# A change to a kernel

A Trainium2 kernel in raw Bass for eight cores. Each change is traced through the code before it is run; then its result is given, and at the end why.

## The reference

~~~python
import jax, jax.numpy as jnp
from jax import lax
import numpy as np
D_MODEL = 2048
BATCH = 4
SEQ = 8192
DEPTH = 4
HEAD_DIM = 64
D_MIX = D_MODEL
D_ATTN = D_MIX // 2
D_GMLP = D_MIX - D_ATTN
N_Q_HEADS = D_ATTN // HEAD_DIM
N_KV_HEADS = 4
N_GMLP_HEADS = D_GMLP // HEAD_DIM
WINDOW = 128
CHUNK = 128
RMS_EPS = 1e-6
D_KV = N_KV_HEADS * HEAD_DIM
D_IN = D_ATTN + 2 * D_KV + D_ATTN + 3 * D_GMLP
kernel_name = "hybrid_swa_sink_gmlp_parallel_heads"
def _rmsnorm(x, g):
    xf = x.astype(jnp.float32)
    y = xf * lax.rsqrt(jnp.mean(xf * xf, axis=-1, keepdims=True) + RMS_EPS)
    return (y * g.astype(jnp.float32)).astype(x.dtype)
def _alibi_slopes(n):
    return jnp.asarray(2.0 ** (-8.0 * np.arange(1, n + 1) / n), dtype=jnp.float32)
def _band(t, nb):
    B, S, H, D = t.shape
    tb = t.reshape(B, nb, WINDOW, H, D)
    prev = jnp.pad(tb, ((0, 0), (1, 0), (0, 0), (0, 0), (0, 0)))[:, :-1]
    return jnp.concatenate([prev, tb], axis=2)
def _swa_gqa_sinks(q, k, v, sinks, slopes):
    B, S, Hq, Dh = q.shape
    Hkv = k.shape[2]
    G = Hq // Hkv
    nb = S // WINDOW
    qb = q.reshape(B, nb, WINDOW, Hkv, G, Dh)
    kb = _band(k, nb)
    vb = _band(v, nb)
    scores = jnp.einsum('bnqhgd,bnkhd->bnhgqk', qb, kb).astype(jnp.float32) * (Dh ** -0.5)
    qpos = jnp.arange(WINDOW)[:, None] + WINDOW
    kpos = jnp.arange(2 * WINDOW)[None, :]
    dist = qpos - kpos
    in_window = (dist >= 0) & (dist < WINDOW)
    not_pad = (jnp.arange(nb)[:, None] > 0) | (kpos >= WINDOW)
    mask = in_window[None] & not_pad[:, None, :]
    sl = slopes.reshape(Hkv, G)
    alibi = -sl[:, :, None, None] * dist.astype(jnp.float32)[None, None]
    scores = jnp.where(mask[None, :, None, None], scores + alibi[None, None], -jnp.inf)
    sink = sinks.astype(jnp.float32).reshape(Hkv, G)[None, None, :, :, None, None]
    m = jnp.maximum(jnp.max(scores, axis=-1, keepdims=True), sink)
    p = jnp.exp(scores - m)
    p = p / (jnp.sum(p, axis=-1, keepdims=True) + jnp.exp(sink - m))
    out = jnp.einsum('bnhgqk,bnkhd->bnqhgd', p.astype(v.dtype), vb)
    return out.reshape(B, S, Hq * Dh)
def _chunked_sgu(u, v, w_s, b_s):
    B, S, H, C = v.shape
    nc = S // CHUNK
    vc = v.reshape(B, nc, CHUNK, H, C)
    w = jnp.tril(w_s)
    mixed = jnp.einsum('hts,bnshc->bnthc', w, vc) + jnp.transpose(b_s)[None, None, :, :, None]
    return u * mixed.reshape(B, S, H, C)
def setup_inputs(seed: int = 0) -> dict:
    key = jax.random.key(seed)
    ks = jax.random.split(key, 9)
    f32 = jnp.float32
    x = jax.random.normal(ks[0], (BATCH, SEQ, D_MODEL), f32)
    norm_g = 1.0 + 0.02 * jax.random.normal(ks[1], (DEPTH, D_MODEL), f32)
    w_in = jax.random.normal(ks[2], (DEPTH, D_MODEL, D_IN), f32) * (D_MODEL ** -0.5)
    q_norm = 1.0 + 0.02 * jax.random.normal(ks[3], (DEPTH, HEAD_DIM), f32)
    k_norm = 1.0 + 0.02 * jax.random.normal(ks[4], (DEPTH, HEAD_DIM), f32)
    sinks = 0.5 * jax.random.normal(ks[5], (DEPTH, N_Q_HEADS), f32)
    w_s = jax.random.normal(ks[6], (DEPTH, N_GMLP_HEADS, CHUNK, CHUNK), f32) * (0.5 * CHUNK ** -0.5)
    b_s = 1.0 + 0.02 * jax.random.normal(ks[7], (DEPTH, N_GMLP_HEADS, CHUNK), f32)
    w_out = jax.random.normal(ks[8], (DEPTH, D_MIX, D_MODEL), f32) * (0.5 * D_MIX ** -0.5)
    return {"x": x, "norm_g": norm_g, "w_in": w_in, "q_norm": q_norm, "k_norm": k_norm,
            "sinks": sinks, "w_s": w_s, "b_s": b_s, "w_out": w_out}
def reference(x, norm_g, w_in, q_norm, k_norm, sinks, w_s, b_s, w_out):
    B, S, _ = x.shape
    slopes = _alibi_slopes(N_Q_HEADS)
    sizes = [D_ATTN, D_KV, D_KV, D_ATTN, D_GMLP, D_GMLP, D_GMLP]
    cuts = [int(c) for c in np.cumsum(sizes)[:-1]]
    for l in range(DEPTH):
        h = _rmsnorm(x, norm_g[l])
        proj = jnp.einsum('bsd,de->bse', h, w_in[l])
        q, k, v, g_a, z_u, z_v, g_b = jnp.split(proj, cuts, axis=-1)
        q = _rmsnorm(q.reshape(B, S, N_Q_HEADS, HEAD_DIM), q_norm[l])
        k = _rmsnorm(k.reshape(B, S, N_KV_HEADS, HEAD_DIM), k_norm[l])
        v = v.reshape(B, S, N_KV_HEADS, HEAD_DIM)
        attn = _swa_gqa_sinks(q, k, v, sinks[l], slopes) * jax.nn.silu(g_a)
        z_u = jax.nn.gelu(z_u, approximate=False).reshape(B, S, N_GMLP_HEADS, HEAD_DIM)
        z_v = jax.nn.gelu(z_v, approximate=False).reshape(B, S, N_GMLP_HEADS, HEAD_DIM)
        sgu = _chunked_sgu(z_u, z_v, w_s[l], b_s[l]).reshape(B, S, D_GMLP) * jax.nn.silu(g_b)
        mix = jnp.concatenate([attn, sgu], axis=-1)
        x = x + jnp.einsum('bse,ed->bsd', mix, w_out[l])
    return x
~~~

## The kernel

This version passes the check below. Parts that the changes do not touch are left out, as marked.

~~~python
import numpy as np
import concourse.bass as bass
import concourse.mybir as mybir
from concourse.bass_utils import run_bass_kernel_spmd
F32 = mybir.dt.float32
BF16 = mybir.dt.bfloat16
AF = mybir.ActivationFunctionType
ALU = mybir.AluOpType
class Buf:
    __slots__ = ("name", "writers", "readers")
    def __init__(self, name):
        self.name = name
        self.writers = {}
        self.readers = {}
class _Op:
    __slots__ = ("eng", "idx", "fn", "deps", "needs_inc", "is_dma", "sem_key", "sem_val", "milestone")
class Sched:
    ENGS = ("pe", "act", "dve", "pool", "sp")
    def __init__(self, nc):
        self.nc = nc
        self.ops = {e: [] for e in self.ENGS}
        self.dma_count = {}
        self.last_dma = {}
    def _record(self, eng, fn, reads, writes, is_dma=False, key=None, waw=True, chain=True):
        op = _Op()
        op.eng = eng
# ... lines 27 to 61 left out
        return op
    def op(self, eng, fn, reads=(), writes=()):
        return self._record(eng, fn, reads, writes)
    def dma(self, fn, reads=(), writes=(), key=None, eng="sp", waw=True, chain=True):
        return self._record(eng, fn, reads, writes, is_dma=True, key=key, waw=waw, chain=chain)
    def emit(self):
# ... lines 68 to 77 left out
        with ExitStack() as st:
            esem = {e: st.enter_context(nc.semaphore("s_" + e)) for e in self.ENGS}
            dsem = {k: st.enter_context(nc.semaphore("d_%s" % str(k))) for k in self.dma_count}
# ... lines 81 to 83 left out
            def gen(ename):
                def body(eng):
                    waited = {}
                    for op in self.ops[ename]:
                        need = {}
                        for d in op.deps:
# ... lines 90 to 93 left out
                            kk = id(s)
                            if waited.get(kk, 0) >= v:
                                continue
                            if kk not in need or need[kk][1] < v:
                                need[kk] = (s, v)
                        for kk, (s, v) in need.items():
                            eng.wait_ge(s, v)
                            waited[kk] = v
                        inst = op.fn(eng)
# ... lines 103 to 106 left out
                    if ename == "sp":
                        for k, cnt in self.dma_count.items():
                            eng.wait_ge(dsem[k], 16 * cnt)
                return body
            for e in self.ENGS:
# ... lines 112 to 114 left out
D = 2048
DIN = 5632
T = 512
NH = 4
EPS = 1e-6
G_ZU, G_ZV, G_GB, G_K, G_V, G_Q, G_GA, G_OS, G_OA = 0, 4, 8, 12, 13, 14, 18, 22, 26
NG = 30
IN_COL = {"q": 0, "k": 1024, "v": 1280, "ga": 1536, "zu": 2560, "zv": 3584, "gb": 4608}
def _host_consts():
    cm = np.zeros((128, 3, 128), np.float32)
# ... lines 125 to 132 left out
    wgt = np.zeros((128, 4, 2, 4, 128), np.float32)
# ... lines 134 to 140 left out
    return cm, wgt.reshape(128, 4096).astype(np.float32)
def layer_tiles(l, depth, nown):
    first = l + 1 if l < depth - 1 else NH
    n = NH + nown - first
    small = (-n) % 4
    big = (n - 3 * small) // 4
    sizes = [4] * big + [3] * small if l == 0 else [3] * small + [4] * big
    out, b = [], first
    for s in sizes:
        out.append((b, s))
        b += s
    return out
def _main(nc, A, DEPTH, NOWN):
    S = Sched(nc)
    MUL, ADD = ALU.mult, ALU.add
    with ExitStack() as st:
        def sb(name, shape, dt):
            return st.enter_context(nc.sbuf_tensor("m_" + name, shape, dt))
        cm = sb("cm", [128, 3, 128], F32)
        idb = sb("idb", [128, 128], BF16)
        ones_bf = sb("ones_bf", [128, 64], BF16)
        esk = sb("esk", [128, DEPTH, 8], F32)
        qkg = sb("qkg", [128, DEPTH], F32)
        kgn = sb("kgn", [128, DEPTH], F32)
        hv = sb("hv", [128, 1], F32)
        gB = sb("gB", [128, D], F32)
        bias = sb("bias", [128, 8, 128], F32)
        wsT = sb("wsT", [128, 16, 128], BF16)
        wgt = sb("wgt", [128, 4096], BF16)
        xs = [sb("xs%d" % i, [128, D], F32) for i in range(2)]
        xr = [sb("xr%d" % i, [128, D], F32) for i in range(4)]
        hb = [sb("hb%d" % i, [128, D], BF16) for i in range(2)]
        hT = sb("hT", [128, 16, T], BF16)
        zu = sb("zu", [128, 8, T], BF16)
        ga = sb("ga", [128, 8, T], BF16)
# ... lines 176 to 180 left out
        wslot = [sb("wslot%d" % i, [128, 4096], BF16) for i in range(4)]
        cst = [sb("cst%d" % i, [128, 2048], F32) for i in range(2)]
        cb = sb("cb", [128, 2048], BF16)
# ... lines 184 to 189 left out
        pp = [st.enter_context(nc.psum_tensor("pp%d" % i, [128, 1024], F32)) for i in range(4)]
        zv = zvq[:, :].rearrange("p (n f) -> p n f", n=4)
        qT = zvq[:, :].rearrange("p (c t) -> p c t", c=8)
        wgt4 = wgt[:, :].rearrange("p (h m n) -> p h m n", h=4, m=2)
        B = Buf
        Bcm, Bidb, Bones, Besk, Bqkg, Bkgn, Bhv, BgB, Bbias, BwsT, Bwgt = [B(n) for n in
            "cm idb ones esk qkg kgn hv gB bias wsT wgt".split()]
        Bxs = [B("xs%d" % i) for i in range(2)]
        Bxr = [B("xr%d" % i) for i in range(4)]
# ... lines 199 to 206 left out
        Bws = [B("ws%d" % i) for i in range(4)]
        Bcst = [B("cst%d" % i) for i in range(2)]
        Bcb = B("cb")
# ... lines 210 to 215 left out
        PB = [B("bank%d" % i) for i in range(8)]
        Bx = [B("x%d" % i) for i in range(NH + NOWN)]
        Bscr = {}
        def bank(b):
            return pp[b // 2][:, (b % 2) * 512:(b % 2) * 512 + 512]
        def bank16(b):
            return bank(b).bitcast(BF16)
        rot = {"b": 0, "ex": 0, "q": 0, "t": 0, "g": 0}
        def nextbank():
            b = rot["b"] % 8
            rot["b"] += 1
            return b
        def nextpair():
            rot["b"] += rot["b"] % 2
            b = rot["b"] % 8
            rot["b"] += 2
            return b
        def turn(key, n=2):
            u = rot[key] % n
            rot[key] += 1
            return u
        def OP(eng, method, reads, writes, **kw):
            S.op(eng, lambda e: getattr(e, method)(**kw), reads=reads, writes=writes)
        def ACT(reads, writes, out, in_, func, **kw):
            OP("act", "activation", reads, writes, out=out, in_=in_, func=func, **kw)
        def TT(eng, reads, writes, out, in0, in1, op):
            OP(eng, "tensor_tensor", reads, writes, out=out, in0=in0, in1=in1, op=op)
        def MM(reads, writes, out, lhsT, rhs, start, stop):
            S.op("pe", lambda e: e.matmul(out, lhsT=lhsT, rhs=rhs, start=start, stop=stop), reads=reads, writes=writes)
        def TR(reads, writes, out, in_, identity):
            S.op("pe", lambda e: e.transpose(out=out, in_=in_, identity=identity), reads=reads, writes=writes)
        def DMA(key, reads, writes, waw=True, eng="sp", chain=True, **kw):
            S.dma(lambda e: e.dma_start(**kw), reads=reads, writes=writes, key=key, waw=waw, eng=eng, chain=chain)
        wq = []
# ... lines 250 to 258 left out
        wst = {"issued": 0, "used": 0}
        first_use = {}
        for i, k in enumerate(wq):
            first_use.setdefault(k, i)
        def permuted(g):
            return G_Q <= g < G_OS
        def load_half(key, l, g, h, ap, buf):
            reads, writes = [], [buf]
            if g >= G_OS:
                n0 = 512 * ((g - G_OS) % 4)
                v = ap.rearrange("p (e n) -> p e n", e=4)
                if g < G_OA:
                    DMA(key, reads, writes, out=v, in_=A["w_out"][l][1024 + 512 * h:1536 + 512 * h, n0:n0 + 512].rearrange(
                        "(e p) n -> p e n", p=128))
                else:
                    for half in range(2):
                        r0 = (8 * h + 4 * half) * 64
                        DMA(key + "h%d" % half, reads, writes, waw=False, out=v[half * 64:half * 64 + 64],
                            in_=A["w_out"][l][r0:r0 + 256, n0:n0 + 512].rearrange("(e d) n -> d e n", d=64))
                return
            v = ap.rearrange("p (kc n) -> p kc n", kc=8)
            rows = A["w_in"][l][1024 * h:1024 * h + 1024, :]
            if permuted(g):
                o0, gg = (IN_COL["ga"], g - G_GA) if g >= G_GA else (IN_COL["q"], g - G_Q)
                jj, g0 = gg // 2, (2 * gg) % 4
                for r in range(2):
                    c0 = o0 + (8 * jj + 4 * r + g0) * 64
                    DMA(key + "h%d" % r, reads, writes, waw=False, out=v[:, :, r * 128:r * 128 + 128],
                        in_=rows[:, c0:c0 + 128].rearrange("(kc p) n -> p kc n", p=128))
                return
            for name, base in (("zu", G_ZU), ("zv", G_ZV), ("gb", G_GB), ("k", G_K), ("v", G_V)):
                if base <= g < base + (1 if name in "kv" else 4):
                    c0 = IN_COL[name] + 256 * (g - base)
            DMA(key, reads, writes, out=v, in_=rows[:, c0:c0 + 256].rearrange("(kc p) n -> p kc n", p=128))
        def cast_half(eng, g, src, dst, wbuf):
            pairs = []
            if permuted(g):
                s5 = src[0].rearrange("p (kc r c d) -> p kc r c d", kc=8, r=2, c=2)
                d5 = dst.rearrange("p (kc c r d) -> p kc c r d", kc=8, r=2, c=2)
                for r in range(2):
                    pairs.append((d5[:, :, :, r, :], s5[:, :, r, :, :]))
            else:
                pairs.append((dst, src[0]))
            for o, i in pairs:
                if eng == "act":
                    ACT([src[1]], [wbuf], out=o, in_=i, func=AF.Copy)
                else:
                    OP(eng, "tensor_copy", [src[1]], [wbuf], out=o, in_=i)
        D0 = 2 + NG
        def slot_of(i):
            return i % 2 if i < D0 else i % 4
        def direct(i):
            return i < D0 and first_use[wq[i]] == i
        f32slot = [wslot[2][:, :].bitcast(F32), wslot[3][:, :].bitcast(F32)]
        dseq = [i for i in range(len(wq)) if direct(i)]
        dpos = {i: p for p, i in enumerate(dseq)}
        dst = {"load": 0, "cast": 0}
        def staging(p, h):
            return (cst[h][:, :], Bcst[h]) if p % 2 == 0 else (f32slot[h], Bws[2 + h])
        def direct_load():
            p = dst["load"]
            if p >= len(dseq):
                return
            dst["load"] += 1
            l, g = wq[dseq[p]]
            for h in range(2):
                load_half("c%d%d" % (p % 2, h), l, g, h, *staging(p, h))
        def direct_cast():
            p = dst["cast"]
            if p >= len(dseq):
                return
            dst["cast"] += 1
            i = dseq[p]
            l, g = wq[i]
            s = slot_of(i)
            for h in range(2):
                cast_half("dve" if h == 0 else "act", g, staging(p, h), wslot[s][:, 2048 * h:2048 * h + 2048], Bws[s])
            Bscr[(l, g)] = B("scr%d_%d" % (l, g))
            direct_load()
            DMA("wo%d" % s, [Bws[s]], [Bscr[(l, g)]], out=A["scr"][l, g], in_=wslot[s][:, :])
        def issue(i):
            l, g = wq[i]
            s = slot_of(i)
            DMA("w%d" % s, [Bscr[(l, g)]], [Bws[s]], out=wslot[s][:, :], in_=A["scr"][l, g])
        conv = {"list": [], "k": 0, "e": 0, "steps": 1, "due": None, "on": False}
        def conv_tick():
            if conv["due"] is not None:
                l, g, h = conv["due"]
                conv["due"] = None
                Bscr.setdefault((l, g), B("scr%d_%d" % (l, g)))
                DMA("cbo", [Bcb], [Bscr[(l, g)]], waw=False, out=A["scr"][l, g][:, 2048 * h:2048 * h + 2048], in_=cb[:, :])
            if not conv["on"]:
                return
            n, k = len(conv["list"]) + 1, conv["k"]
            conv["e"] += 1
            if k >= n or conv["e"] * n < (k + 1) * conv["steps"]:
                return
            if k >= 1:
                l, g, h = conv["list"][k - 1]
                cast_half("act", g, (cst[(k - 1) % 2][:, :], Bcst[(k - 1) % 2]), cb[:, :], Bcb)
                conv["due"] = (l, g, h)
            if k < n - 1:
                l, g, h = conv["list"][k]
                load_half("c0%d" % (k % 2), l, g, h, cst[k % 2][:, :], Bcst[k % 2])
            conv["k"] += 1
        def next_w():
            i = wst["used"]
            wst["used"] += 1
            ahead = i + 1 if i < D0 else i + 3
            while wst["issued"] <= min(ahead, len(wq) - 1):
                k = wst["issued"]
                if direct(k):
                    direct_cast()
                else:
                    issue(k)
                wst["issued"] += 1
            if i >= D0:
                conv_tick()
            return slot_of(i)
        def xsrc(l, blk):
            if l > 0:
                return A["x_scr"][blk]
            return A["xh"][blk * 128:blk * 128 + 128, :] if blk < NH else A["x"][(blk - NH) * 128:(blk - NH) * 128 + 128, :]
# ... lines 382 to 388 left out
        def prep_load():
            k = ps["load"]
            if k >= len(prep_list):
                return
            ps["load"] += 1
            l, blk, _ = prep_list[k]
            DMA("xs%d" % (k % 2), [Bx[blk]], [Bxs[k % 2]], out=xs[k % 2][:, :], in_=xsrc(l, blk))
        gl = {"l": -1}
        def prep_b():
            k = ps["b"]
            if k >= len(prep_list):
                return
            ps["b"] += 1
            l = prep_list[k][0]
            u = k % 2
            if gl["l"] != l:
                gl["l"] = l
                DMA("gB", [], [BgB], out=gB[:, :], in_=A["norm_g"][l].partition_broadcast(128))
            ACT([Bxs[u]], [Bhb[u], Bstt[u]], out=hb[u][:, :], in_=xs[u][:, :], func=AF.Square, accum_out=stt[u][:, 0:1])
            ACT([Bstt[u]], [Bstt[u]], out=stt[u][:, 1:2], in_=stt[u][:, 0:1], func=AF.Ln, scale=1.0 / D, bias=EPS)
            ACT([Bstt[u]], [Bstt[u]], out=stt[u][:, 0:1], in_=stt[u][:, 1:2], func=AF.Exp, scale=-0.5)
            OP("dve", "scalar_tensor_tensor", [Bxs[u], Bstt[u], BgB], [Bhb[u]], out=hb[u][:, :], in0=xs[u][:, :],
               scalar=stt[u][:, 0:1], in1=gB[:, :], op0=MUL, op1=MUL)
            prep_load()
        def prep_c():
            k = ps["c"]
            if k >= len(prep_list):
                return
            ps["c"] += 1
            n = prep_list[k][2]
            u = k % 2
            for hh in range(2):
                b = nextbank()
                for i in range(8):
                    c = 8 * hh + i
                    TR([Bhb[u], Bidb], [PB[b]], bank16(b)[:, i * 128:i * 128 + 128], hb[u][:, c * 128:c * 128 + 128], idb[:, :])
                ACT([PB[b]], [BhT[n]], out=hT[:, 8 * hh:8 * hh + 8, n * 128:n * 128 + 128],
                    in_=bank16(b).rearrange("p (c t) -> p c t", c=8), func=AF.Copy)
        def layer_consts(l, stage):
            for r in range(2):
                DMA("bias%d" % r, [], [Bbias], waw=(r == 0), out=bias[64 * r:64 * r + 64, :, :],
                    in_=A["b_s"][l].rearrange("(j r) t -> r j t", r=2)[r].partition_broadcast(64))
            for q in range(2):
                DMA("wsf%d" % q, [], [stage[q][1]], out=stage[q][0].rearrange("p (h s) -> p h s", h=8),
                    in_=A["w_s"][l][8 * q:8 * q + 8].rearrange("h t s -> t h s"))
            def rest():
                for hq in range(4):
                    b = nextbank()
                    c = hq // 2
                    for i in range(4):
                        o = (4 * (hq % 2) + i) * 128
                        TR([stage[c][1], Bcm], [PB[b]], bank(b)[:, i * 128:i * 128 + 128], stage[c][0][:, o:o + 128], cm[:, 0, :])
                    TT("dve", [PB[b], Bcm], [BwsT], out=wsT[:, 4 * hq:4 * hq + 4, :],
                       in0=bank(b).rearrange("p (h t) -> p h t", h=4),
                       in1=cm[:, 2, :].unsqueeze(1).to_broadcast([128, 4, 128]), op=MUL)
            return rest
        def proj_B(s, cc, nb):
            b = nextbank()
            w = wslot[s][:, :].rearrange("p (kc n) -> p kc n", kc=16)
            for kc in range(16):
                MM([Bws[s]] + BhT[0:nb], [PB[b]], bank(b)[:, 0:nb * 128], w[:, kc, cc * 128:cc * 128 + 128],
                   hT[:, kc, 0:nb * 128], kc == 0, kc == 15)
            return b
        def proj_A(s, slots):
            b = nextpair()
            pv = pp[b // 2][:, :].rearrange("p (n f) -> p n f", n=4)
            w = wslot[s][:, :].rearrange("p (kc n) -> p kc n", kc=16)
            for i, n in enumerate(slots):
                for kc in range(16):
                    MM([Bws[s], BhT[n]], [PB[b + i // 2]], pv[:, i, :], hT[:, kc, n * 128:n * 128 + 128], w[:, kc, :],
                       kc == 0, kc == 15)
            return b
# ... lines 461 to 486 left out
        def v_out(b, nb, off):
            pb = [PB[b], PB[b + 1]] if nb > 2 else [PB[b]]
            OP("dve", "tensor_copy", pb, [Bvv], out=vv[:, off:off + nb, :],
               in_=pp[b // 2][:, 0:nb * 256].rearrange("p (n f) -> p n f", n=nb))
        def mini(l):
            s = next_w()
            u = head_norm(proj_A(s, [3]), 1)
            s = next_w()
            b = proj_A(s, [3])
            head_T(u, 1, l, None, 0)
            v_out(b, 1, 0)
        def att_S(n, jj):
            banks = [None] * 4
            for m in range(2):
                for hf in range(2):
                    rows = slice(64 * hf, 64 * hf + 64)
                    b = nextbank()
                    MM([BkT] + Bz[4 * jj:4 * jj + 4], [PB[b]], bank(b), kT[rows, jj, (n + m) * 128:(n + m + 1) * 128],
                       qT[rows, 4 * jj:4 * jj + 4, n * 128:(n + 1) * 128], True, True)
                    banks[2 * hf + m] = b
            return banks
        def att_E(n, jj, banks, masked):
            idx = [None] * 4
            for m in range(2):
# ... lines 511 to 522 left out
            return idx
        def att_OL(n, jj, idx):
            bO, bL = nextbank(), nextbank()
            for m in range(2):
# ... lines 527 to 536 left out
            return bO, bL
        def att_post(l, n, jj, mm):
            bO, bL = mm
            u = turn("t")
            for g in range(4):
                ACT([PB[bL], Besk], [Btf[u]], out=tf[u][:, g * 128:g * 128 + 128], in_=bank(bL)[:, g * 128:g * 128 + 128],
                    func=AF.Ln, bias=esk[:, l, 4 * jj + g:4 * jj + g + 1])
            ACT([Btf[u]], [Btf[u]], out=tf[u][:, :], in_=tf[u][:, :], func=AF.Exp, scale=-1.0)
            TT("dve", [PB[bO], Btf[u]], [Btf[u]], out=tf[u][:, :], in0=bank(bO), in1=tf[u][:, :], op=MUL)
            dst = ga[:, 4 * jj:4 * jj + 4, n * 128:(n + 1) * 128]
            TT("pool", [Btf[u], Bga[jj][n]], [Bga[jj][n]], out=dst, in0=tf[u][:, :].rearrange("p (g q) -> p g q", g=4), in1=dst, op=MUL)
        DMA("cm", [], [Bcm], out=cm[:, :, :], in_=A["cmat"][:, :, :])
        prep_load()
        prep_load()
        OP("dve", "tensor_copy", [Bcm], [Bidb], out=idb[:, :], in_=cm[:, 0, :])
        OP("dve", "tensor_copy", [Bcm], [Bones], out=ones_bf[:, :], in_=cm[:, 1, 0:64])
        prep_b()
        prep_c()
        direct_load()
        direct_load()
        prep_b()
        mini(0)
# ... lines 559 to 562 left out
        consts0 = layer_consts(0, [(xr[q][:, 0:1024], Bxr[q]) for q in range(2)])
        for q in range(2):
            DMA("wg%d" % q, [], [Bxr[2 + q]], out=xr[2 + q][:, :], in_=A["wgt"][:, 2048 * q:2048 * q + 2048])
        DMA("hv", [], [Bhv], out=hv[:, :], in_=A["hv"][:, :])
        for r in range(2):
            DMA("qg%d" % r, [], [Bqkg], waw=(r == 0), out=qkg[64 * r:64 * r + 64, :], in_=A["q_norm"].rearrange("l d -> d l"),
                allow_slow_non_contiguous=True)
            DMA("kg%d" % r, [], [Bkgn], waw=(r == 0), out=kgn[64 * r:64 * r + 64, :], in_=A["k_norm"].rearrange("l d -> d l"),
                allow_slow_non_contiguous=True)
            for l in range(DEPTH):
                DMA("es%d" % r, [], [Besk], waw=False, out=esk[64 * r:64 * r + 64, l, :].rearrange("p (j g) -> p j g", j=2),
                    in_=A["sinks"][l].rearrange("(j r g) -> r j g", j=2, r=2)[r].partition_broadcast(64))
        def finish_consts():
            consts0()
            for q in range(2):
                OP("dve", "tensor_copy", [Bxr[2 + q]], [Bwgt], out=wgt[:, 2048 * q:2048 * q + 2048], in_=xr[2 + q][:, :])
            TT("dve", [Bqkg, Bkgn], [Bqkg], out=qkg[:, :], in0=qkg[:, :], in1=kgn[:, :], op=MUL)
        stores = []
        def tile(l, ti, b0, nb, last, prev):
# ... lines 582 to 593 left out
            for g in range(4):
                s = next_w()
                b = proj_A(s, list(range(nb)))
                ACT([PB[b], PB[b + 1]], [Bz[2 * n + g // 2] for n in range(nb)], out=zv[:, 0:nb, g * 256:g * 256 + 256],
                    in_=pp[b // 2][:, 0:nb * 256].rearrange("p (n f) -> p n f", n=nb), func=AF.Gelu)
            if l == 0 and ti == 0:
                finish_consts()
            for n in range(nb):
                DMA("xr%d" % n, [Bx[b0 + n]], [Bxr[n]], out=xr[n][:, :], in_=xsrc(l, b0 + n))
# ... lines 603 to 630 left out
            E = {}
            def unit_S(i):
                n, jj = units[i]
                return att_S(n, jj)
            def unit_E(i, banks):
                n, jj = units[i]
                E[i] = att_E(n, jj, banks, b0 + n == NH)
# ... lines 638 to 662 left out
            units = [(n, jj) for jj in range(2) for n in range(nb)]
            def slot_gen(base, src, bsrc):
                for q in range(4):
                    s = next_w()
                    w = wslot[s][:, :].rearrange("p (e n) -> p e n", e=8)
                    for n in range(nb):
                        b = nextbank()
                        for e in range(8):
                            MM([Bws[s], bsrc(e, n)], [PB[b]], bank(b), src[:, e, n * 128:(n + 1) * 128], w[:, e, :], e == 0, e == 7)
                        xo = xr[n][:, 512 * q:512 * q + 512]
                        TT("dve", [PB[b], Bxr[n]], [Bxr[n]], out=xo, in0=xo, in1=bank(b), op=ADD)
                        yield
            os_slots = slot_gen(G_OS, zu, lambda e, n: Bzu[e])
            conv["on"] = False
            unit_E(1, unit_S(1))
            next(os_slots)
# ... lines 679 to 691 left out
            nprep = last["nprep"]
            rest = None
            if last["layer_end"] and l + 1 < DEPTH:
                rest = layer_consts(l + 1, [(cst[q][:, 0:1024], Bcst[q]) for q in range(2)])
# ... lines 696 to 702 left out
            for i in range(4 * nb):
                next(oa_slots)
                if done < nprep and i >= 1 and (i - 1) % step == 0:
                    prep_c()
                    done += 1
                    if ps["b"] < ps["c"] + min(2, nprep - done):
                        prep_b()
                if rest is not None and i == 2:
                    rest()
            for _ in oa_slots:
                pass
            while done < nprep:
                prep_c()
                done += 1
                if ps["b"] < ps["c"] + min(2, nprep - done):
                    prep_b()
            def flush():
                for n in range(nb):
                    blk = b0 + n
                    dst = A["x_scr"][blk] if l + 1 < DEPTH else A["out"][(blk - NH) * 128:(blk - NH) * 128 + 128, :]
                    DMA("xo%d" % n, [Bxr[n]], [Bx[blk]], out=dst, in_=xr[n][:, :])
            stores.append(flush)
        every = [(l, ti, b0, nb) for l in range(DEPTH) for ti, (b0, nb) in enumerate(layer_tiles(l, DEPTH, NOWN))]
        for k, (l, ti, b0, nb) in enumerate(every):
            if ti == 0 and l + 1 < DEPTH:
                order = [G_K, G_V] + list(range(G_K)) + list(range(G_Q, NG))
                conv.update(list=[(l + 1, g, h) for g in order for h in range(2)], k=0, e=0)
                conv["steps"] = (NG - 4) * sum(1 for q, (_, m) in enumerate(layer_tiles(l, DEPTH, NOWN)) if m == 4 and (l, q) != (0, 0)) - 4
            nxt = every[k + 1] if k + 1 < len(every) else None
            end = nxt is None or nxt[0] != l
            nprep = 0 if nxt is None else nxt[3] + (1 if end else 0)
            tile(l, ti, b0, nb, {"nprep": nprep, "layer_end": end}, every[k - 1][3] if ti > 0 else 0)
# ... lines 735 to 737 left out
def build_nc(NOWN=32, DEPTH=4):
    nc = bass.Bass("TRN2", target_bir_lowering=False)
    A = {}
    def inp(name, shape, dt=F32):
        A[name] = nc.dram_tensor(name, shape, dt, kind="ExternalInput").ap()
# ... lines 743 to 755 left out
    A["out"] = nc.dram_tensor("out", [NOWN * 128, D], F32, kind="ExternalOutput").ap()
    A["scr"] = nc.dram_tensor("scr", [DEPTH, NG, 128, 4096], BF16, kind="Internal").ap()
    A["x_scr"] = nc.dram_tensor("x_scr", [NH + NOWN, 128, D], F32, kind="Internal").ap()
# ... lines 759 to 761 left out
    cm, wgt = _host_consts()
# ... lines 763 to 774 left out
_NC_CACHE = {}
def kernel(x, norm_g, w_in, q_norm, k_norm, sinks, w_s, b_s, w_out):
    NOWN, DEPTH = 32, 4
# ... lines 778 to 782 left out
    key = (NOWN, DEPTH)
    if key not in _NC_CACHE:
# ... lines 785 to 795 left out
~~~

## The check

Each version is built for the chip and then run in the instruction-level simulator with its race detector on. The run must end, and the outputs must be finite and agree with the reference within bounds. A version can fail by a data race, a semaphore race, a deadlock, NaN or inf, wrong values, a read of memory that it has not written, or a refusal by the build. The simulator fills memory that was never written with NaN and refuses most reads of bytes that still belong to an earlier tile.

## Change 1, to the kernel above

~~~diff
--- before.py
+++ after.py
@@ -260,119 +260,174 @@
         first_use = {}
         for i, k in enumerate(wq):
             first_use.setdefault(k, i)
+        PAIRS = [G_K] + list(range(0, G_K, 2)) + list(range(G_Q, G_OS, 2))
+        UNITS = [("in", g, q) for g in PAIRS for q in range(4)] + [("out", g, h) for g in range(G_OS, NG) for h in range(2)]
         def permuted(g):
             return G_Q <= g < G_OS
-        def load_half(key, l, g, h, ap, buf):
-            reads, writes = [], [buf]
-            if g >= G_OS:
-                n0 = 512 * ((g - G_OS) % 4)
-                v = ap.rearrange("p (e n) -> p e n", e=4)
-                if g < G_OA:
-                    DMA(key, reads, writes, out=v, in_=A["w_out"][l][1024 + 512 * h:1536 + 512 * h, n0:n0 + 512].rearrange(
-                        "(e p) n -> p e n", p=128))
+        def load_unit(key, l, unit, ap, buf):
+            kind, g, q = unit
+            v = ap.rearrange("p (e n) -> p e n", e=4)
+            if kind == "in":
+                for name, base, top in (("zu", G_ZU, G_ZV), ("zv", G_ZV, G_GB), ("gb", G_GB, G_K), ("k", G_K, G_Q),
+                                        ("q", G_Q, G_GA), ("ga", G_GA, G_OS)):
+                    if base <= g < top:
+                        c0 = IN_COL[name] + 256 * (g - base)
+                DMA(key, [], [buf], out=v, in_=A["w_in"][l][512 * q:512 * q + 512, c0:c0 + 512].rearrange("(e p) n -> p e n", p=128))
+                return
+            n0 = 512 * ((g - G_OS) % 4)
+            if g < G_OA:
+                DMA(key, [], [buf], out=v, in_=A["w_out"][l][1024 + 512 * q:1536 + 512 * q, n0:n0 + 512].rearrange(
+                    "(e p) n -> p e n", p=128))
+                return
+            for half in range(2):
+                r0 = (8 * q + 4 * half) * 64
+                DMA(key + "h%d" % half, [], [buf], waw=False, out=v[half * 64:half * 64 + 64],
+                    in_=A["w_out"][l][r0:r0 + 256, n0:n0 + 512].rearrange("(e d) n -> d e n", d=64))
+        def cast(eng, src, out, in_, wbuf):
+            if eng == "act":
+                ACT([src], [wbuf], out=out, in_=in_, func=AF.Copy)
+            else:
+                OP(eng, "tensor_copy", [src], [wbuf], out=out, in_=in_)
+        def cast_pair(eng, g, ap, src, dsts):
+            for i, (d, wbuf) in enumerate(dsts):
+                if permuted(g):
+                    s6 = ap.rearrange("p (e r i c d) -> p e r i c d", e=4, r=2, i=2, c=2)
+                    d5 = d.rearrange("p (e c r d) -> p e c r d", e=4, c=2, r=2)
+                    for r in range(2):
+                        cast(eng, src, d5[:, :, :, r, :], s6[:, :, r, i, :, :], wbuf)
                 else:
-                    for half in range(2):
-                        r0 = (8 * h + 4 * half) * 64
-                        DMA(key + "h%d" % half, reads, writes, waw=False, out=v[half * 64:half * 64 + 64],
-                            in_=A["w_out"][l][r0:r0 + 256, n0:n0 + 512].rearrange("(e d) n -> d e n", d=64))
-                return
-            v = ap.rearrange("p (kc n) -> p kc n", kc=8)
-            rows = A["w_in"][l][1024 * h:1024 * h + 1024, :]
-            if permuted(g):
-                o0, gg = (IN_COL["ga"], g - G_GA) if g >= G_GA else (IN_COL["q"], g - G_Q)
-                jj, g0 = gg // 2, (2 * gg) % 4
-                for r in range(2):
-                    c0 = o0 + (8 * jj + 4 * r + g0) * 64
-                    DMA(key + "h%d" % r, reads, writes, waw=False, out=v[:, :, r * 128:r * 128 + 128],
-                        in_=rows[:, c0:c0 + 128].rearrange("(kc p) n -> p kc n", p=128))
-                return
-            for name, base in (("zu", G_ZU), ("zv", G_ZV), ("gb", G_GB), ("k", G_K), ("v", G_V)):
-                if base <= g < base + (1 if name in "kv" else 4):
-                    c0 = IN_COL[name] + 256 * (g - base)
-            DMA(key, reads, writes, out=v, in_=rows[:, c0:c0 + 256].rearrange("(kc p) n -> p kc n", p=128))
-        def cast_half(eng, g, src, dst, wbuf):
-            pairs = []
-            if permuted(g):
-                s5 = src[0].rearrange("p (kc r c d) -> p kc r c d", kc=8, r=2, c=2)
-                d5 = dst.rearrange("p (kc c r d) -> p kc c r d", kc=8, r=2, c=2)
-                for r in range(2):
-                    pairs.append((d5[:, :, :, r, :], s5[:, :, r, :, :]))
-            else:
-                pairs.append((dst, src[0]))
-            for o, i in pairs:
-                if eng == "act":
-                    ACT([src[1]], [wbuf], out=o, in_=i, func=AF.Copy)
+                    cast(eng, src, d.rearrange("p (e n) -> p e n", e=4), ap.rearrange("p (e i n) -> p e i n", e=4, i=2)[:, :, i, :], wbuf)
+        D0 = 2 + NG
+        DOUT = 2 + G_OS
+        def slot_of(i):
+            return i % 2 if DOUT <= i < D0 else i % 4
+        stage_in = [(cst[q][:, :], Bcst[q]) for q in range(2)] + [(xr[q][:, :], Bxr[q]) for q in range(4)]
+        stage_out = stage_in[0:2] + [(wslot[q][:, :].bitcast(F32), Bws[q]) for q in (2, 3)]
+        dun = []
+        for unit in UNITS:
+            if unit == ("in", G_GB, 0):
+                dun.append(("ws", 0, 0))
+            if unit == ("in", G_Q, 0):
+                dun += [("wgt", 0, q) for q in range(2)]
+            dun.append(unit)
+        n_in = sum(1 for u in dun if u[0] != "out")
+        dst = {"load": 0, "cast": 0, "busy": {6: True, 7: True}}
+        def stage_of(p):
+            return p % 6 if p < n_in else (0, 1, 6, 7)[(p - n_in) % 4]
+        def stage(p):
+            k = stage_of(p)
+            return stage_in[k] if k < 6 else stage_out[k - 4]
+        def direct_load():
+            while dst["load"] < len(dun) and not dst["busy"].get(stage_of(dst["load"])):
+                p = dst["load"]
+                dst["load"] += 1
+                k = stage_of(p)
+                dst["busy"][k] = True
+                ap, buf = stage(p)
+                kind, g, q = dun[p]
+                if kind == "ws":
+                    DMA("d%d" % k, [], [buf], out=ap.rearrange("p (h s) -> p h s", h=16), in_=A["w_s"][0].rearrange("h t s -> t h s"))
+                elif kind == "wgt":
+                    DMA("d%d" % k, [], [buf], out=ap, in_=A["wgt"][:, 2048 * q:2048 * q + 2048])
                 else:
-                    OP(eng, "tensor_copy", [src[1]], [wbuf], out=o, in_=i)
-        D0 = 2 + NG
-        def slot_of(i):
-            return i % 2 if i < D0 else i % 4
-        def direct(i):
-            return i < D0 and first_use[wq[i]] == i
-        f32slot = [wslot[2][:, :].bitcast(F32), wslot[3][:, :].bitcast(F32)]
-        dseq = [i for i in range(len(wq)) if direct(i)]
-        dpos = {i: p for p, i in enumerate(dseq)}
-        dst = {"load": 0, "cast": 0}
-        def staging(p, h):
-            return (cst[h][:, :], Bcst[h]) if p % 2 == 0 else (f32slot[h], Bws[2 + h])
-        def direct_load():
-            p = dst["load"]
-            if p >= len(dseq):
-                return
-            dst["load"] += 1
-            l, g = wq[dseq[p]]
-            for h in range(2):
-                load_half("c%d%d" % (p % 2, h), l, g, h, *staging(p, h))
-        def direct_cast():
-            p = dst["cast"]
-            if p >= len(dseq):
-                return
-            dst["cast"] += 1
-            i = dseq[p]
-            l, g = wq[i]
+                    load_unit("d%d" % k, 0, dun[p], ap, buf)
+        def direct_cast(i):
+            g = wq[i][1]
             s = slot_of(i)
-            for h in range(2):
-                cast_half("dve" if h == 0 else "act", g, staging(p, h), wslot[s][:, 2048 * h:2048 * h + 2048], Bws[s])
-            Bscr[(l, g)] = B("scr%d_%d" % (l, g))
-            direct_load()
-            DMA("wo%d" % s, [Bws[s]], [Bscr[(l, g)]], out=A["scr"][l, g], in_=wslot[s][:, :])
+            slots = [s, s + 1] if i < DOUT else [s]
+            left = 4 if i < DOUT else 2
+            while left:
+                p = dst["cast"]
+                dst["cast"] += 1
+                ap, buf = stage(p)
+                kind, gu, q = dun[p]
+                if kind == "ws":
+                    mix_matrices(ap, buf)
+                elif kind == "wgt":
+                    OP("dve", "tensor_copy", [buf], [Bwgt], out=wgt[:, 2048 * q:2048 * q + 2048], in_=ap)
+                elif kind == "in":
+                    cast_pair("dve", g, ap, buf, [(wslot[z][:, 1024 * q:1024 * q + 1024], Bws[z]) for z in slots])
+                    left -= 1
+                else:
+                    cast("dve" if q == 0 else "act", buf, wslot[s][:, 2048 * q:2048 * q + 2048], ap, Bws[s])
+                    left -= 1
+                dst["busy"][stage_of(p)] = False
+                direct_load()
+            for n, z in enumerate(slots):
+                Bscr[(0, g + n)] = B("scr0_%d" % (g + n))
+                DMA("wo%d" % z, [Bws[z]], [Bscr[(0, g + n)]], out=A["scr"][0, g + n], in_=wslot[z][:, :])
         def issue(i):
             l, g = wq[i]
             s = slot_of(i)
             DMA("w%d" % s, [Bscr[(l, g)]], [Bws[s]], out=wslot[s][:, :], in_=A["scr"][l, g])
-        conv = {"list": [], "k": 0, "e": 0, "steps": 1, "due": None, "on": False}
+        conv = {"list": [(l, u) for l in range(1, DEPTH) for u in UNITS], "k": 0, "e": 0, "n": 0, "steps": 1, "loaded": None, "on": False}
+        def conv_cast():
+            if conv["loaded"] is None:
+                return
+            l, unit, k = conv["loaded"]
+            conv["loaded"] = None
+            kind, g, q = unit
+            src, Bsrc = cst[k][:, :], Bcst[k]
+            if kind == "in":
+                if permuted(g):
+                    cast_pair("act", g, src, Bsrc, [(cb[:, 0:1024], Bcb), (cb[:, 1024:2048], Bcb)])
+                else:
+                    cast("act", Bsrc, cb[:, :].rearrange("p (i e n) -> p e i n", i=2, e=4), src.rearrange("p (e i n) -> p e i n", e=4, i=2), Bcb)
+                for n in range(2):
+                    Bscr.setdefault((l, g + n), B("scr%d_%d" % (l, g + n)))
+                DMA("cbo", [Bcb], [Bscr[(l, g)], Bscr[(l, g + 1)]], waw=False, eng="act",
+                    out=A["scr"][l, g:g + 2].rearrange("g p n -> p g n")[:, :, 1024 * q:1024 * q + 1024],
+                    in_=cb[:, :].rearrange("p (g n) -> p g n", g=2))
+            else:
+                cast("act", Bsrc, cb[:, :], src, Bcb)
+                Bscr.setdefault((l, g), B("scr%d_%d" % (l, g)))
+                DMA("cbo", [Bcb], [Bscr[(l, g)]], waw=False, eng="act", out=A["scr"][l, g][:, 2048 * q:2048 * q + 2048], in_=cb[:, :])
         def conv_tick():
-            if conv["due"] is not None:
-                l, g, h = conv["due"]
-                conv["due"] = None
-                Bscr.setdefault((l, g), B("scr%d_%d" % (l, g)))
-                DMA("cbo", [Bcb], [Bscr[(l, g)]], waw=False, out=A["scr"][l, g][:, 2048 * h:2048 * h + 2048], in_=cb[:, :])
             if not conv["on"]:
                 return
-            n, k = len(conv["list"]) + 1, conv["k"]
             conv["e"] += 1
-            if k >= n or conv["e"] * n < (k + 1) * conv["steps"]:
+            if conv["e"] * (len(conv["list"]) + DEPTH) < conv["n"] * conv["steps"]:
                 return
-            if k >= 1:
-                l, g, h = conv["list"][k - 1]
-                cast_half("act", g, (cst[(k - 1) % 2][:, :], Bcst[(k - 1) % 2]), cb[:, :], Bcb)
-                conv["due"] = (l, g, h)
-            if k < n - 1:
-                l, g, h = conv["list"][k]
-                load_half("c0%d" % (k % 2), l, g, h, cst[k % 2][:, :], Bcst[k % 2])
-            conv["k"] += 1
+            conv["n"] += 1
+            conv_cast()
+            if conv["k"] < len(conv["list"]):
+                l, unit = conv["list"][conv["k"]]
+                k = conv["k"] % 2
+                conv["k"] += 1
+                load_unit("c%d" % k, l, unit, cst[k][:, :], Bcst[k])
+                conv["loaded"] = (l, unit, k)
         def next_w():
             i = wst["used"]
             wst["used"] += 1
-            ahead = i + 1 if i < D0 else i + 3
-            while wst["issued"] <= min(ahead, len(wq) - 1):
-                k = wst["issued"]
-                if direct(k):
-                    direct_cast()
+            if i < D0:
+                if i == DOUT:
+                    dst["busy"][6] = dst["busy"][7] = False
+                    direct_load()
+                if i == 0:
+                    ready = [0]
+                elif i < DOUT:
+                    ready = [] if i % 2 else [i, i + 2]
                 else:
-                    issue(k)
-                wst["issued"] += 1
-            if i >= D0:
+                    ready = [i + 1] if i + 1 < D0 else []
+                for k in ready:
+                    if k >= wst["issued"]:
+                        n = 2 if k < DOUT else 1
+                        if first_use[wq[k]] == k:
+                            direct_cast(k)
+                        else:
+                            for z in range(n):
+                                issue(k + z)
+                        wst["issued"] = k + n
+                if i == D0 - 1:
+                    for k in (D0, D0 + 2, D0 + 3):
+                        issue(k)
+            else:
+                if i == D0:
+                    issue(D0 + 1)
+                    wst["issued"] = D0 + 4
+                while wst["issued"] <= min(i + 3, len(wq) - 1):
+                    issue(wst["issued"])
+                    wst["issued"] += 1
                 conv_tick()
             return slot_of(i)
         def xsrc(l, blk):
@@ -392,7 +447,7 @@
                 return
             ps["load"] += 1
             l, blk, _ = prep_list[k]
-            DMA("xs%d" % (k % 2), [Bx[blk]], [Bxs[k % 2]], out=xs[k % 2][:, :], in_=xsrc(l, blk))
+            DMA("xs%d" % (k % 2), [Bx[blk]], [Bxs[k % 2]], eng="act" if 2 <= k < 7 else "sp", out=xs[k % 2][:, :], in_=xsrc(l, blk))
         gl = {"l": -1}
         def prep_b():
             k = ps["b"]
@@ -424,24 +479,19 @@
                     TR([Bhb[u], Bidb], [PB[b]], bank16(b)[:, i * 128:i * 128 + 128], hb[u][:, c * 128:c * 128 + 128], idb[:, :])
                 ACT([PB[b]], [BhT[n]], out=hT[:, 8 * hh:8 * hh + 8, n * 128:n * 128 + 128],
                     in_=bank16(b).rearrange("p (c t) -> p c t", c=8), func=AF.Copy)
-        def layer_consts(l, stage):
+        def layer_bias(l, eng):
             for r in range(2):
-                DMA("bias%d" % r, [], [Bbias], waw=(r == 0), out=bias[64 * r:64 * r + 64, :, :],
+                DMA("bias%d" % r, [], [Bbias], waw=(r == 0), eng=eng, out=bias[64 * r:64 * r + 64, :, :],
                     in_=A["b_s"][l].rearrange("(j r) t -> r j t", r=2)[r].partition_broadcast(64))
-            for q in range(2):
-                DMA("wsf%d" % q, [], [stage[q][1]], out=stage[q][0].rearrange("p (h s) -> p h s", h=8),
-                    in_=A["w_s"][l][8 * q:8 * q + 8].rearrange("h t s -> t h s"))
-            def rest():
-                for hq in range(4):
-                    b = nextbank()
-                    c = hq // 2
-                    for i in range(4):
-                        o = (4 * (hq % 2) + i) * 128
-                        TR([stage[c][1], Bcm], [PB[b]], bank(b)[:, i * 128:i * 128 + 128], stage[c][0][:, o:o + 128], cm[:, 0, :])
-                    TT("dve", [PB[b], Bcm], [BwsT], out=wsT[:, 4 * hq:4 * hq + 4, :],
-                       in0=bank(b).rearrange("p (h t) -> p h t", h=4),
-                       in1=cm[:, 2, :].unsqueeze(1).to_broadcast([128, 4, 128]), op=MUL)
-            return rest
+        def mix_matrices(ap, buf):
+            for hq in range(4):
+                b = nextbank()
+                for i in range(4):
+                    o = (4 * hq + i) * 128
+                    TR([buf, Bcm], [PB[b]], bank(b)[:, i * 128:i * 128 + 128], ap[:, o:o + 128], cm[:, 0, :])
+                TT("dve", [PB[b], Bcm], [BwsT], out=wsT[:, 4 * hq:4 * hq + 4, :],
+                   in0=bank(b).rearrange("p (h t) -> p h t", h=4),
+                   in1=cm[:, 2, :].unsqueeze(1).to_broadcast([128, 4, 128]), op=MUL)
         def proj_B(s, cc, nb):
             b = nextbank()
             w = wslot[s][:, :].rearrange("p (kc n) -> p kc n", kc=16)
@@ -548,11 +598,22 @@
         DMA("cm", [], [Bcm], out=cm[:, :, :], in_=A["cmat"][:, :, :])
         prep_load()
         prep_load()
+        DMA("hv", [], [Bhv], eng="act", out=hv[:, :], in_=A["hv"][:, :])
+        for r in range(2):
+            DMA("qg%d" % r, [], [Bqkg], waw=(r == 0), eng="act", out=qkg[64 * r:64 * r + 64, :], in_=A["q_norm"].rearrange("l d -> d l"),
+                allow_slow_non_contiguous=True)
+            DMA("kg%d" % r, [], [Bkgn], waw=(r == 0), eng="act", out=kgn[64 * r:64 * r + 64, :], in_=A["k_norm"].rearrange("l d -> d l"),
+                allow_slow_non_contiguous=True)
+        for r in range(2):
+            for l in range(DEPTH):
+                DMA("es%d_%d" % (r, l), [], [Besk], waw=False, eng="act",
+                    out=esk[64 * r:64 * r + 64, l, :].rearrange("p (j g) -> p j g", j=2),
+                    in_=A["sinks"][l].rearrange("(j r g) -> r j g", j=2, r=2)[r].partition_broadcast(64))
+        layer_bias(0, "act")
         OP("dve", "tensor_copy", [Bcm], [Bidb], out=idb[:, :], in_=cm[:, 0, :])
         OP("dve", "tensor_copy", [Bcm], [Bones], out=ones_bf[:, :], in_=cm[:, 1, 0:64])
         prep_b()
         prep_c()
-        direct_load()
         direct_load()
         prep_b()
         mini(0)
@@ -560,23 +621,7 @@
             prep_c()
             if n < 3:
                 prep_b()
-        consts0 = layer_consts(0, [(xr[q][:, 0:1024], Bxr[q]) for q in range(2)])
-        for q in range(2):
-            DMA("wg%d" % q, [], [Bxr[2 + q]], out=xr[2 + q][:, :], in_=A["wgt"][:, 2048 * q:2048 * q + 2048])
-        DMA("hv", [], [Bhv], out=hv[:, :], in_=A["hv"][:, :])
-        for r in range(2):
-            DMA("qg%d" % r, [], [Bqkg], waw=(r == 0), out=qkg[64 * r:64 * r + 64, :], in_=A["q_norm"].rearrange("l d -> d l"),
-                allow_slow_non_contiguous=True)
-            DMA("kg%d" % r, [], [Bkgn], waw=(r == 0), out=kgn[64 * r:64 * r + 64, :], in_=A["k_norm"].rearrange("l d -> d l"),
-                allow_slow_non_contiguous=True)
-            for l in range(DEPTH):
-                DMA("es%d" % r, [], [Besk], waw=False, out=esk[64 * r:64 * r + 64, l, :].rearrange("p (j g) -> p j g", j=2),
-                    in_=A["sinks"][l].rearrange("(j r g) -> r j g", j=2, r=2)[r].partition_broadcast(64))
-        def finish_consts():
-            consts0()
-            for q in range(2):
-                OP("dve", "tensor_copy", [Bxr[2 + q]], [Bwgt], out=wgt[:, 2048 * q:2048 * q + 2048], in_=xr[2 + q][:, :])
-            TT("dve", [Bqkg, Bkgn], [Bqkg], out=qkg[:, :], in0=qkg[:, :], in1=kgn[:, :], op=MUL)
+        TT("dve", [Bqkg, Bkgn], [Bqkg], out=qkg[:, :], in0=qkg[:, :], in1=kgn[:, :], op=MUL)
         stores = []
         def tile(l, ti, b0, nb, last, prev):
             cols = nb * 128
@@ -596,10 +641,11 @@
                 b = proj_A(s, list(range(nb)))
                 ACT([PB[b], PB[b + 1]], [Bz[2 * n + g // 2] for n in range(nb)], out=zv[:, 0:nb, g * 256:g * 256 + 256],
                     in_=pp[b // 2][:, 0:nb * 256].rearrange("p (n f) -> p n f", n=nb), func=AF.Gelu)
-            if l == 0 and ti == 0:
-                finish_consts()
-            for n in range(nb):
-                DMA("xr%d" % n, [Bx[b0 + n]], [Bxr[n]], out=xr[n][:, :], in_=xsrc(l, b0 + n))
+            def load_xr():
+                for n in range(nb):
+                    DMA("xr%d" % n, [Bx[b0 + n]], [Bxr[n]], out=xr[n][:, :], in_=xsrc(l, b0 + n))
+            if not (l == 0 and ti == 0):
+                load_xr()
             for g in range(4):
                 s = next_w()
                 for cc in range(2):
@@ -672,6 +718,8 @@
                         xo = xr[n][:, 512 * q:512 * q + 512]
                         TT("dve", [PB[b], Bxr[n]], [Bxr[n]], out=xo, in0=xo, in1=bank(b), op=ADD)
                         yield
+            if l == 0 and ti == 0:
+                load_xr()
             os_slots = slot_gen(G_OS, zu, lambda e, n: Bzu[e])
             conv["on"] = False
             unit_E(1, unit_S(1))
@@ -692,7 +740,12 @@
             nprep = last["nprep"]
             rest = None
             if last["layer_end"] and l + 1 < DEPTH:
-                rest = layer_consts(l + 1, [(cst[q][:, 0:1024], Bcst[q]) for q in range(2)])
+                conv["on"] = False
+                conv_cast()
+                layer_bias(l + 1, "sp")
+                k = conv["k"] % 2
+                DMA("c%d" % k, [], [Bcst[k]], out=cst[k][:, :].rearrange("p (h s) -> p h s", h=16), in_=A["w_s"][l + 1].rearrange("h t s -> t h s"))
+                rest = (cst[k][:, :], Bcst[k])
                 prep_c()
                 prep_b()
                 mini(l + 1)
@@ -708,7 +761,7 @@
                     if ps["b"] < ps["c"] + min(2, nprep - done):
                         prep_b()
                 if rest is not None and i == 2:
-                    rest()
+                    mix_matrices(*rest)
             for _ in oa_slots:
                 pass
             while done < nprep:
@@ -723,11 +776,9 @@
                     DMA("xo%d" % n, [Bxr[n]], [Bx[blk]], out=dst, in_=xr[n][:, :])
             stores.append(flush)
         every = [(l, ti, b0, nb) for l in range(DEPTH) for ti, (b0, nb) in enumerate(layer_tiles(l, DEPTH, NOWN))]
+        conv["steps"] = sum((NG - 4 if k + 1 == len(every) or every[k + 1][0] == l else NG - 8)
+                            for k, (l, ti, b0, nb) in enumerate(every) if nb == 4 and l + 1 < DEPTH and k > 0) - 1
         for k, (l, ti, b0, nb) in enumerate(every):
-            if ti == 0 and l + 1 < DEPTH:
-                order = [G_K, G_V] + list(range(G_K)) + list(range(G_Q, NG))
-                conv.update(list=[(l + 1, g, h) for g in order for h in range(2)], k=0, e=0)
-                conv["steps"] = (NG - 4) * sum(1 for q, (_, m) in enumerate(layer_tiles(l, DEPTH, NOWN)) if m == 4 and (l, q) != (0, 0)) - 4
             nxt = every[k + 1] if k + 1 < len(every) else None
             end = nxt is None or nxt[0] != l
             nprep = 0 if nxt is None else nxt[3] + (1 if end else 0)
~~~

### Trace

1. Hunks in order.
- `load_unit`, `cast`, `cast_pair` replace the half loads: 512-column units, two groups per pair.
- Direct path: staging in `cst`, `xr`, then `wslot[2..3]`; keys `d0..d7`; `Bwgt`, `BwsT` filled inside it.
- `conv`: one list for three layers; `cbo` moves to the ACT queue.
- `next_w`: new slot schedule. `prep_load`: k 2..6 on ACT.
- `layer_bias`, `mix_matrices` replace `layer_consts`; constants load early on ACT, with eight `es` keys.
- `load_xr` in the first tile moves to just before `os_slots`.
- Layer end: `conv["on"] = False`, `conv_cast()`, `w_s` into one `cst`. `conv["steps"]` is global.

2. Do units carry the right weights? `in` reads rows 512q+128e+p and 512 columns. A slot is 16×256, so unit q owns kc 4q..4q+3, elements 1024q..1024q+1023, which is the cast target. For K, c0 = 1024 and 512 columns: k, then v at 1280. Good. For g=16, c0 = 512, heads 8..15. The old group gg took heads 8jj+4r+g0+c with g0 = 0 or 2. `s6` splits a head as 4r+2i+c, so i selects g0 = 2i. `d5` keeps (c r d). Sizes: 4·2·2·2·64 = 2048 and 4·2·2·64 = 1024. Each side has at most three free dims. Layouts agree.

3. The conversion cast writes cb as (i e n) from (e i n): 2·4·256 = 2048. The DMA writes `[:, :, 1024q:1024q+1024]` of two groups from `(g n)`. The permuted form puts i=0 at 0:1024 and i=1 at 1024:2048. Same addresses.

4. Direct sequence. The `dun` list has 44 `in` units, one `ws` and two `wgt`, so `n_in` = 47, then 16 `out` units: 63. The first `direct_load()` fills stages 0..5 before `mini(0)`. Each cast frees its stage and loads the next. Does an `out` cast ever precede its load? p=47 is stage 0, free after p=42; p=48 is stage 1, free after 43; p=49 is stage 6, held busy. `direct_cast(24)` at i=22 uses only 47 and 48. At i=24 stages 6 and 7 open and 49..52 load; `direct_cast(25)` then takes 49 and 50. Every cast has its load recorded earlier.

5. Slots by hand. i=0 casts pair 0 into slots 0,1. i=2 casts pairs 2 (2,3) and 4 (0,1) after mini's matmuls. i=4 casts 6 into 2,3, whose users 2 and 3 are already recorded. i=12 issues 14 and 15 from scratch, where `Bscr[(0,12)]` and `(0,13)` exist since i=0. i=14 casts 16, with `wgt` ahead of it. i=20 casts 22; i=22 casts 24 to slot 0, last used by 20. i=24 casts 25 to slot 1; i=30 casts 31.

6. Are `wslot[2..3]` safe as staging? They open at i=24, after users 22 and 23 are recorded; the load writes `Bws[2]`, so its readers are in the tracker. At i=31, `for k in (D0, D0 + 2, D0 + 3)` refills slots 0, 2, 3: slot 0's user 30 is recorded and all staging casts finished at i=30. At i=32 slot 1 is filled and `issued` = 36. i=33 issues 36 to slot 0. No index is skipped or doubled.

7. Constants: `ws` precedes G_GB's units, cast at i=8. `BwsT` is thus written before the old point, after the fourth zv group. `mix_matrices` takes banks inside `next_w`, called before the caller takes its own; zv group 1 has already been evacuated. `wgt` is cast at i=14, before units run. The qkg product sits after `mini(0)` as before, with both loads recorded.

8. Could `load_xr` overwrite staging? Stages 2..5 end at p=46, cast at i=20. The `next(os_slots)` after `load_xr` draws index 24, so i=20 has passed. The first reader of `xr` is the ADD in `slot_gen`. Ordered through `Bxr`.

9. Is layer l+1 converted in time? Tiles of four: 7 counted in layer 0, 7 in layer 1, 6 in layer 2. Ticks 7·26=182, 6·26+22=178, 5·26+22=152; total 512, steps 511. List plus DEPTH is 184. By e=182, floor(65.5)+1 = 66 fires, 65 casts against 60 needed. By e=360, 130 fires, at least 129 casts against 120. Index 180, casting the last unit, fires near e=500, before the final OS slots. The counts hold if ticks occur where `steps` counts them; the line turning `conv["on"]` back on is left out.

10. Layer end: `conv_cast()` consumes the pending `cst`, and `w_s` goes to `conv["k"] % 2`, the other buffer, already cast. A tick before i==2 would overwrite it, but `conv["on"] = False` stands, and NG-8 counts no OA ticks there. Whether left-out lines of `tile` re-enable it is not shown.

11. DMA on the ACT queue: `cbo` reads what ACT wrote just before. The Trainium skill's DMA page puts such waits on the issuing sequencer, so queue order alone would not cover the cast. The record names `[Bcb]` as read after a write to `Bcb`; `_record` is partly left out, so no elision can be asserted. `DMA` already passes `eng` and `chain`. The next cast waits through cb's DMA reader. For `xs`, the dve reader also covers the Square, through `Bstt`.

12. Shared keys: `cbo`, `c0`, `xs0`, `bias0` keep chain on by default; switching engine does not unchain. The `es` writers are disjoint, all first writes with `waw=False`. `bias` r=1 follows r=0 on one engine at each layer. OA halves with `waw=False` land in stages whose casts are recorded as readers. Keys number some dozens, below the 256 on the core, of which some are reserved.

13. Deadlock? Every dependency points to an earlier recorded op and engines follow record order, so no cycle forms.

14. Weighing: no printed line yields a fault. The riskiest new access is `w_s` in the single `cst[k]`, closed by `conv["on"] = False`; next is the ACT-queue `cbo`, closed by the `[Bcb]` read. The forecast is a pass, with residual risk of a race in the unseen dependency code.

Verdict before the run: it passes the check (chance of passing: 83 in 100).

### Result

The version passed the check. It also gave the right result on a Trainium2 chip.

## Why change 1 passed

A near version gave wrong values:

~~~text
output 0 (4, 8192, 2048): relative error 3.044e-02 (under 2e-2 is asked for); farthest at (3, 4099, 159): -1.1670812368392944 for -0.16249607503414154
~~~

From that version to this one:

~~~diff
--- before.py
+++ after.py
@@ -407,11 +407,9 @@
                     ready = [0]
                 elif i < DOUT:
-                    ready = [i + i % 2, i + i % 2 + 2] if i < DOUT - 2 else [DOUT]
+                    ready = [] if i % 2 else [i, i + 2]
                 else:
                     ready = [i + 1] if i + 1 < D0 else []
                 for k in ready:
-                    if k >= DOUT or k >= wst["issued"]:
-                        if k < wst["issued"]:
-                            continue
+                    if k >= wst["issued"]:
                         n = 2 if k < DOUT else 1
                         if first_use[wq[k]] == k:
~~~

The place most easily broken is slot reuse in the direct phase. Below `DOUT`, `slot_of(i)` gives index i and index i+4 the same slot, and `next_w()` records casts before the caller records its matmuls. The rule comes from the code: no cast may be recorded into a slot whose current index still has to be read.

The passing line `ready = [] if i % 2 else [i, i + 2]` keeps it. At i=2 pair 4 fills slots 0 and 1, after both readers in `mini(0)`. At i=4 pair 6 fills slots 2 and 3, after indices 2 and 3.

The near version's `[i + i % 2, i + i % 2 + 2]` gave [2, 4] at i=1, so pair 4 entered slots 0 and 1 before the value projection of `mini(0)` read slot 1. At i=3 pair 6 overwrote slot 3 in the same way, and so on for each odd i up to 19. The tracker then orders the matmul after the wrong cast, so the numbers are finite and wrong, with no race.

The message gives 3.044e-02 against 2e-2 and names no slot. Its farthest point, row 4099, lies in block `NH` of a core that starts at row 4096, which the first tile of layer 0 covers; that link is likely. Scratch copies are stored straight after each cast, so later tiles get correct weights.

The trace in hindsight. The forecast was right. Step 5 decided it: it walked the slots and found the earlier users recorded before pairs 4 and 6 are cast. It did not say that `next_w()` records casts before its caller's matmul, which is why an odd i below `DOUT` must not cast pair i+3, whose second slot is the one being handed out.



Recounted: 44+1+2 = 47 and 63 direct units; ticks 182+178+152 = 512; 66 fires by e=182, 130 by e=360; index 180 fires at e=500.

Steps 9 and 10 rested on left-out lines of `tile` that turn `conv["on"]` back on; steps 11 and 13 rested on the unseen parts of `_record`. The pass settles these for the simulator, and the correct chip result agrees.

To carry over. When a prefetch fills pairs of rotating slots inside the function that hands out a slot, walk odd and even indices, and check that every earlier index of a refilled slot, the one being handed out included, has had its reader recorded.
